# A change to a kernel

A Trainium2 kernel in Tile for eight cores. Each change is traced through the code before it is run; then its result is given, and at the end why.

## The inputs

From the reference program:

~~~python
D_MODEL = 1024
BATCH = 1
SEQ = 512
DEPTH = 1
HEAD_DIM = 64
A_HEADS = 8
A_WIDTH = A_HEADS * HEAD_DIM
DECAY_LORA = 64
ICLR_LORA = 64
GATE_LORA = 160
GN_EPS = 64e-5
B_HEADS = 8
B_WIDTH = B_HEADS * HEAD_DIM
MOBA_BLOCK = 256
MOBA_TOP_K = 3
MOBA_Q_CHUNK = 16
FFN_HIDDEN = ((8 * D_MODEL // 3 + 255) // 256) * 256
RMS_EPS = 1e-6
SHIFT_WIDTH = 3 * A_WIDTH + DECAY_LORA + ICLR_LORA + GATE_LORA
PROJ_WIDTH = SHIFT_WIDTH + 3 * B_WIDTH + 2 * D_MODEL
kernel_name = "hybrid_rwkv7_moba_gated_block"
_drawn_inputs = setup_float32
def setup_float32(seed: int = 0) -> dict:
    key = jax.random.key(0)
    ks = jax.random.split(key, 22)
    L = DEPTH
    f32 = jnp.float32
    def nrm(k, shape, scale):
        return jax.random.normal(k, shape, f32) * scale
    return {
        "x": nrm(ks[0], (BATCH, SEQ, D_MODEL), 1.0),
        "norm_mix_g": 1.0 + nrm(ks[1], (L, D_MODEL), 0.02),
        "w_in": nrm(ks[2], (L, D_MODEL, PROJ_WIDTH), D_MODEL ** -0.5),
        "mu_shift": jax.random.uniform(ks[3], (L, SHIFT_WIDTH), f32),
        "w0": jax.random.uniform(ks[4], (L, A_WIDTH), f32, -6.0, 0.0),
        "w_decay_up": nrm(ks[5], (L, DECAY_LORA, A_WIDTH), 0.5 * DECAY_LORA ** -0.5),
        "a0": nrm(ks[6], (L, A_WIDTH), 0.5),
        "w_iclr_up": nrm(ks[7], (L, ICLR_LORA, A_WIDTH), ICLR_LORA ** -0.5),
        "w_gate_up": nrm(ks[8], (L, GATE_LORA, A_WIDTH), GATE_LORA ** -0.5),
        "k_k": 0.85 + nrm(ks[9], (L, A_WIDTH), 0.05),
        "k_a": 1.0 + nrm(ks[10], (L, A_WIDTH), 0.05),
        "r_k": nrm(ks[11], (L, A_HEADS, HEAD_DIM), 0.1),
        "ln_x_w": 1.0 + nrm(ks[12], (L, A_WIDTH), 0.02),
        "ln_x_b": nrm(ks[13], (L, A_WIDTH), 0.02),
        "w_up_a": nrm(ks[14], (L, A_WIDTH, D_MODEL), A_WIDTH ** -0.5),
        "w_up_b": nrm(ks[15], (L, B_WIDTH, D_MODEL), B_WIDTH ** -0.5),
        "w_o": nrm(ks[16], (L, D_MODEL, D_MODEL), D_MODEL ** -0.5),
        "norm_ffn_g": 1.0 + nrm(ks[17], (L, D_MODEL), 0.02),
        "w_ffn_in": nrm(ks[18], (L, D_MODEL, 2 * FFN_HIDDEN), D_MODEL ** -0.5),
        "w_ffn_out": nrm(ks[19], (L, FFN_HIDDEN, D_MODEL), FFN_HIDDEN ** -0.5),
        "norm_final_g": 1.0 + nrm(ks[20], (D_MODEL,), 0.02),
    }
def setup_float32(seed=0):
    import zlib
    import numpy as np
    out = dict(_drawn_inputs(seed))
    spreads = {}
    factors = {'norm_mix_g': 3.801,
     'w_decay_up': 7.212,
     'k_k': 27.079,
     'k_a': 3.041,
     'ln_x_w': 61.998,
     'ln_x_b': 59.278,
     'norm_ffn_g': 11.659,
     'norm_final_g': 8.763}
    for name, (base, spread) in spreads.items():
        noise = np.random.default_rng([zlib.crc32(name.encode()), seed]).standard_normal(out[name].shape)
        drawn = base * np.exp(spread * noise) if base else spread * noise
        out[name] = __import__('jax').numpy.asarray(drawn.astype(out[name].dtype))
    for name, factor in factors.items():
        out[name] = (out[name] * factor).astype(out[name].dtype)
    return out
def setup_inputs():
    return {k: jnp.asarray(v).astype(jnp.bfloat16) for k, v in setup_float32(0).items()}
~~~

## The kernel

This version passes the check below. Parts that the changes do not touch are left out, as marked.

~~~python
import contextlib
import ml_dtypes
import numpy as np
import concourse.bass as bass
from concourse import mybir
BF = mybir.dt.bfloat16
F = mybir.dt.float32
ALU = mybir.AluOpType
ACT = mybir.ActivationFunctionType
KAPPA = 0.5 * float(np.exp(-0.5))
GROUPS = [list(range(8))]
def input_shard_spec():
    eight = ("core_a", "core_b", "hbm")
    spec = {"x": (None, eight, None), "w_ffn_out": (None, eight, None), "r_k": (None, eight, None)}
    for n in ("w0", "a0", "k_k", "k_a", "ln_x_w", "ln_x_b"):
        spec[n] = (None, eight)
    for n in ("w_decay_up", "w_iclr_up"):
        spec[n] = (None, None, eight)
    return spec
def _consts():
    p = np.arange(128)
    c = {}
    c["ident"] = np.eye(128)
    same = (p[:, None] // 64) == (p[None, :] // 64)
    s, t = p[:, None], p[None, :]
    sc, t6 = p[:, None] % 64, np.arange(64)[None, :]
    tt, ss = p[:, None] % 32, np.arange(32)[None, :]
    lv = []
    for b in (1, 2, 4, 8, 16):
        lv.append((tt // (2 * b) == ss // (2 * b)) & (tt % (2 * b) >= b) & (ss % (2 * b) < b))
    lev1T = (tt // 2 == ss // 2) & (ss % 2 >= 1) & (tt % 2 < 1)
    c["lev01"] = np.concatenate([lv[0], lev1T], 1)
    c["lev"] = np.concatenate(lv[1:], 1)
    c["i32"] = tt == ss
    c["mMD"] = np.concatenate([sc < t6, sc <= t6], 1)
    c["mLE"] = np.concatenate([(sc < 32) & (t6 >= 32), sc <= t6], 1)
    c["neg_qk"] = np.where(p[None, :] > p[:, None], -1e20, 0.0)
    c["neg_kq"] = np.where(p[:, None] > p[None, :], -1e20, 0.0)
    sm = np.zeros((128, 2, 32))
    for k in range(2):
        for q in range(128):
            sm[q, k, k * 16 + q % 16] = 1.0
    c["sumM"] = sm.reshape(128, 64)
    cols, off = {}, 0
    for k, v in c.items():
        cols[k] = (off, v.shape[1])
        off += v.shape[1]
    arr = np.concatenate([np.asarray(v, np.float32) for v in c.values()], 1).astype(ml_dtypes.bfloat16)
    return arr, cols
def kernel(tc, ins, outs):
    nc = tc.nc
    out = outs[0]
    pid = nc.sync.partition_id()
    with contextlib.ExitStack() as st:
# ... lines 55 to 57 left out
        def S(shape, dt=BF, name=None, tag=None, bufs=1):
            cnt[0] += 1
            nm = f"{name or 's'}_{cnt[0]}"
            return sb.tile(shape, dt, name=nm, tag=tag or nm, bufs=bufs)
        BUFS = {"pj": 3, "ch": 4, "tp": 1}
        def PM(tag, shape=(128, 512), dt=F):
            cnt[0] += 1
            return pp.tile(list(shape), dt, name=f"{tag}_{cnt[0]}", tag=tag, bufs=BUFS[tag])
        sync, act, dve, pe, pool = nc.sync, nc.scalar, nc.vector, nc.tensor, nc.gpsimd
        mm = pe.matmul
        def load(dst, src, **kw):
            sync.dma_start(out=dst, in_=src, **kw)
        def colv(ap):
            return ap.rearrange("(p o) -> p o", o=1)
# ... lines 72 to 77 left out
        def C(k):
            o, n = ccol[k]
            return cst[:, o : o + n]
        ident = C("ident")
# ... lines 82 to 84 left out
        w_in = ins["w_in"][0].rearrange("(k p) c -> p k c", p=128)
        def cols(base, n=64):
            return w_in[:, :, bass.ds(pid * n + base, n)]
        wl = S([128, 8, 128], name="wl")
# ... lines 89 to 93 left out
        prf = S([128, 12], F, name="prf")
        pool.memset(prm[:], 0.0)
        mu = ins["mu_shift"][0]
        load(prm[0:64, 0:3], mu[0:1536].rearrange("(a h c) -> h c a", a=3, h=8)[bass.ds(pid, 1)].rearrange("h c a -> (h c) a"), allow_slow_non_contiguous=True)
        load(prm[:, 8:9], colv(mu[1536:1664]))
        for j, n in enumerate(("w0", "a0", "k_k", "k_a")):
            pool.dma_start(out=prm[0:64, 3 + j : 4 + j], in_=colv(ins[n][0]))
        wda = S([128, 64], name="wda")
        load(wda[0:64], ins["w_decay_up"][0])
# ... lines 103 to 106 left out
        dve.memset(dz[:, 0:256], 0.0)
        pool.memset(dz[:, 256:512], 0.0)
        wm = PM("pj")
        def warm(n, cols_=512):
            for _ in range(n):
                mm(wm[:, 0:cols_], dz[:, 0:128], dz[:, 0:cols_], start=True, stop=True)
        warm(7)
        halfneg = S([128, 4], F, name="halfneg")
        pool.memset(halfneg[:], -0.5)
        KA = S([128, 512], name="KA")
        QA = S([128, 512], name="QA")
        mugd = S([128, 2], name="mugd")
        c21 = S([128, 2], F, name="c21")
        rmask = S([128, 256], BF, name="rmask")
        dve.memset(rmask[:], 1.0)
        dve.memset(rmask[:].rearrange("p (c t) -> p c t", t=64)[:, :, 0:1], 0.0)
        dve.memset(KA[64:128, :], 0.0)
        dve.memset(KA[64:65, :], 1.0)
        dve.memset(QA[64:128, :], 0.0)
        dve.memset(QA[96:98, :], 1.0)
        pool.memset(mugd[:], 0.0)
        pool.memset(c21[64:128, :], -0.5)
        Pt = [S([128, 4, 65], BF, name="Pt") for _ in range(2)]
        VB = [S([128, 2, 65], BF, name="VB") for _ in range(2)]
# ... lines 131 to 133 left out
        hT = S([128, 9, 512], name="hT", tag="hT")
# ... lines 135 to 159 left out
        def exchange(dst, src, **pat):
            with tc.collective(replica_groups=GROUPS, shared_outs=[dst], sems=1) as cc:
                (recv,) = cc.sems
                inc = cc.remote_dma_broadcast_einops(dst, src, remote_sem=recv, **pat)
                cc.wait_inc(recv, inc, acquire=[dst])
        exchange(hT[:, 1:9], hTo[:].rearrange("p k t -> p (k t)"), repeat="R p f -> S p R f")
        hTv = hT[:, 1:9].rearrange("p r (k t) -> p k r t", t=64)
        scr = S([1, 8], name="scr")
        pairf = S([128, 128], F, name="pairf")
        pa_ = np.arange(128)
        pairnp = ((pa_[:, None] % 32 == pa_[None, :] % 32) & (pa_[:, None] // 64 == pa_[None, :] // 64)).astype(np.float32)
        pdram = nc.inline_tensor(pairnp, name="pairs")
        load(scr[:], hTo[0:1, 0, 0:8])
        wvv = S([128, 8, 128], name="wvv")
        wqk = S([128, 8, 128], name="wqk")
        load(wvv[:, :, 0:64], cols(1024))
        load(wvv[:, :, 64:128], cols(2848))
        lo = ccol["neg_qk"][0]
        load(cst[:, 128:lo], cdram[:, 128:lo])
        load(wqk[:, :, 0:64], cols(1824))
        load(wqk[:, :, 64:128], cols(2336))
        load(cst[:, lo:], cdram[:, lo:])
        hpv = S([128, 8], name="hpv")
        load(hpv[:], hT[:, bass.ds(pid, 1), :].rearrange("p o (k t) -> p (o k) t", t=64)[:, :, 63], allow_slow_non_contiguous=True)
        pos = np.arange(512)
        al = np.zeros((8, 2, 512), np.float32)
# ... lines 186 to 193 left out
        lnb = S([128, 64], name="lnb")
# ... lines 195 to 225 left out
        for p_ in range(2):
            for h in range(2):
                o = 64 * p_ + 32 * h
                load(gf[o : o + 32, :], ins["norm_final_g"][512 * h : 512 * h + 512].partition_broadcast(32))
        dve.tensor_copy(prf[:], prm[:])
        dve.tensor_copy(prf[64:128, 3:6], prf[0:64, 3:6])
        dve.tensor_copy(prf[64:128, 1:2], prf[0:64, 0:1])
        om = S([128, 12], F, name="om")
        dve.tensor_scalar(om[:], prf[:], -1.0, 1.0, ALU.mult, ALU.add)
        hb = S([128, 2], F, name="hb")
        dve.tensor_scalar(hb[:], prf[:, 3:5], 0.5, None, ALU.mult)
        dve.tensor_scalar(c21[0:64, 0:1], prf[0:64, 6:7], 0.5, None, ALU.mult)
        dve.tensor_scalar(c21[0:64, 1:2], prf[0:64, 6:7], -0.5, 1.0, ALU.mult, ALU.add)
        def proj(ps, w, lohi=(0, 512)):
            r0, r1 = lohi[0] // 64, lohi[1] // 64
            for k in range(8):
                mm(ps[:].rearrange("p (r t) -> p r t", t=64), w[:, k, :], hTv[:, k, r0:r1], start=k == 0, stop=k == 7)
        HS = [(0, 0, 256), (1, 256, 512)]
        H_ = lambda shape, dt, nm: [S(shape, dt, name=nm) for _ in range(2)]
        wa, kr, vv = H_([128, 256], BF, "wa"), H_([128, 256], BF, "kr"), H_([128, 256], BF, "vv")
        twd, thw, tha = H_([64, 256], BF, "twd"), H_([128, 256], F, "thw"), H_([128, 256], BF, "tha")
        cs, kkf, sq = H_([128, 256], F, "cs"), H_([128, 256], BF, "kkf"), H_([64, 256], BF, "sq")
        fac, kb, IP = H_([128, 256], BF, "fac"), H_([128, 256], BF, "kb"), H_([128, 256], BF, "IP")
        kn, KB, KBh = H_([128, 256], BF, "kn"), H_([128, 256], BF, "KB"), H_([128, 256], BF, "KBh")
        ssb, inv = H_([128, 2], F, "ssb"), H_([128, 2], F, "inv")
        AR = H_([128, 2, 2, 128], BF, "AR")
        DG = H_([64, 4, 64], BF, "DG")
        tsw, tsk, tsv = H_([128, 256], F, "tsw"), H_([128, 256], F, "tsk"), H_([128, 256], F, "tsv")
        psw, psk, psv, pwa, pss, pbk = ([None] * 2 for _ in range(6))
        c4 = lambda ap: ap.rearrange("p (c t) -> p c t", t=64)
        i4v = lambda ap: ap.rearrange("p (i c t) -> p i c t", i=2, c=2)
        P4 = lambda n: Pt[n][:].rearrange("p (i c) t -> p i c t", c=2)
        AR5 = lambda n: AR[n][:].rearrange("p i a (c t) -> p i a c t", c=2)
        def half(n):
            return (256 * n, 256 * n + 256)
        def projw(n):
            psw[n] = PM("pj", (128, 256))
            proj(psw[n], wl, half(n))
        def projk(n):
            psk[n] = PM("pj", (128, 256))
            proj(psk[n], wkr, half(n))
        def t_(dst, ps, j, n):
            act.activation(dst[n][:], ps[n][:], ACT.Copy, scale=om[:, j : j + 1])
        def sh_(o, t, ps, j, n):
            dve.scalar_tensor_tensor(o[n][:, 1:256], ps[n][:, 0:255], prf[:, j : j + 1], t[n][:, 1:256], ALU.mult, ALU.add)
            if n == 0:
                dve.tensor_copy(o[0][:, 0:1], t[0][:, 0:1])
            else:
                dve.scalar_tensor_tensor(o[1][:, 0:1], ps[0][:, 255:256], prf[:, j : j + 1], t[1][:, 0:1], ALU.mult, ALU.add)
        def twd_(n):
            act.activation(twd[n][:], wa[n][0:64, :], ACT.Tanh)
        def pwa_(n):
            pwa[n] = [PM("ch", (128, 256)) for _ in range(2)]
            for j, (lw, rh) in enumerate(((wda[0:64], twd[n][:]), (wda[64:128], wa[n][64:128, :]))):
                for o in (0, 64):
                    mm(pwa[n][j][o : o + 64, :], lw, rh, start=True, stop=True, skip_group_check=True)
        def th_(dst, n, j):
            act.activation(dst[n][:], pwa[n][j][:], ACT.Tanh, scale=0.5, bias=hb[:, j : j + 1])
        def kkl(n):
            dve.tensor_scalar(kkf[n][0:64], kr[n][0:64], prf[0:64, 5:6], None, ALU.mult)
            dve.tensor_tensor(sq[n][:], kkf[n][0:64], kkf[n][0:64], ALU.mult)
        def kku(n):
            act.activation(kkf[n][64:128], kr[n][0:64], ACT.Copy, scale=prf[0:64, 5:6])
        def ssq_(n):
            pss[n] = PM("ch", (128, 2))
            for i in range(2):
                mm(pss[n][:, i : i + 1], sq[n][:, 128 * i : 128 * i + 128], onec[0:64, :], start=i == 0, stop=True, skip_group_check=True)
        def ssb_(n):
            dve.tensor_scalar(ssb[n][:], pss[n][:], 1e-24, None, ALU.max)
            pool.tensor_tensor(inv[n][:], ssb[n][:], halfneg[:, 0:2], ALU.pow)
        def plus1(n):
            dve.tensor_scalar(thw[n][:], thw[n][:], 1.0, None, ALU.add)
        def scan_(n):
            dve.tensor_tensor_scan(cs[n][:], rmask[:], thw[n][:], 0.0, ALU.mult, ALU.add)
        def fac_(n):
            pool.tensor_scalar(fac[n][:], tha[n][:], c21[:, 0:1], c21[:, 1:2], ALU.mult, ALU.add)
        def exps(n):
            act.activation(Pt[n][:, :, 1:65], c4(cs[n][:]), ACT.Exp, scale=-KAPPA)
            act.activation(IP[n][:], cs[n][:], ACT.Exp, scale=KAPPA)
        def bc_(n):
            pbk[n] = PM("ch", (128, 256))
            for i in range(2):
                mm(pbk[n][:, 128 * i : 128 * i + 128], inv[n][:, i : i + 1].to_broadcast([128, 128]), identf[:], start=i == 0, stop=True, skip_group_check=True)
        def knAB(n):
            dve.tensor_tensor(kn[n][:], pbk[n][:], kkf[n][:], ALU.mult)
            dve.tensor_tensor(kb[n][0:64], kr[n][0:64], fac[n][0:64], ALU.mult)
            dve.tensor_tensor(AR5(n)[:, :, 0], i4v(kn[n][:]), P4(n)[:, :, :, 0:64], ALU.mult)
            dve.tensor_tensor(kb[n][64:128], kn[n][64:128], fac[n][64:128], ALU.mult)
            dve.tensor_tensor(KB[n][0:64], kb[n][0:64], IP[n][0:64], ALU.mult)
            dve.tensor_tensor(KB[n][64:128], kb[n][64:128], IP[n][64:128], ALU.mult)
        def projv(n, ks):
            if ks[0] == 0:
                psv[n] = PM("pj", (128, 256))
            for k in ks:
                mm(psv[n][:].rearrange("p (r t) -> p r t", t=64), wvv[:, k, :], hTv[:, k, 4 * n : 4 * n + 4], start=k == 0, stop=k == 7)
        psq = []
        def projq(ks):
            if ks[0] == 0:
                psq.append(PM("pj"))
            for k in ks:
                mm(psq[0][:].rearrange("p (r t) -> p r t", t=64), wqk[:, k, :], hTv[:, k], start=k == 0, stop=k == 7)
        R = lambda a_, b_: list(range(a_, b_))
        projw(0)
        t_(tsw, psw, 8, 0)
        sh_(wa, tsw, psw, 8, 0)
        projw(1)
        t_(tsw, psw, 8, 1)
        twd_(0)
        sh_(wa, tsw, psw, 8, 1)
        projk(0)
        pwa_(0)
        t_(tsk, psk, 1, 0)
        sh_(kr, tsk, psk, 1, 0)
        th_(thw, 0, 0)
        projk(1)
        twd_(1)
        pwa_(1)
        th_(tha, 0, 1)
        kkl(0)
        plus1(0)
        t_(tsk, psk, 1, 1)
        th_(thw, 1, 0)
        projv(0, R(0, 3))
        ssq_(0)
        scan_(0)
        ssb_(0)
        fac_(0)
        kku(0)
        sh_(kr, tsk, psk, 1, 1)
        projv(0, R(3, 8))
        projv(1, R(0, 4))
        plus1(1)
        kkl(1)
        exps(0)
        ssq_(1)
        projv(1, R(4, 8))
        bc_(0)
        scan_(1)
        ssb_(1)
        th_(tha, 1, 1)
        fac_(1)
        kku(1)
        t_(tsv, psv, 2, 0)
        exps(1)
        t_(tsv, psv, 2, 1)
        sh_(vv, tsv, psv, 2, 0)
        projq(R(0, 4))
        knAB(0)
        bc_(1)
        knAB(1)
        L01, Lb, XX = [None] * 2, [None] * 2, [None] * 2
        MD, LE = H_([128, 2, 2, 64], BF, "MD"), H_([128, 2, 2, 64], BF, "LE")
        G, KBt, Vt = H_([128, 2, 128], BF, "G"), H_([128, 2, 128], BF, "KBt"), H_([128, 2, 64], BF, "Vt")
        lev = C("lev").rearrange("p (b s) -> p b s", b=4)
        mk = lambda k: C(k).unsqueeze(1).to_broadcast([128, 2, 128])
        def lmat(n):
            pL = PM("ch", (128, 2, 2, 32))
            for a in range(2):
                for i in range(2):
                    for q in range(4):
                        ts = slice(32 * q, 32 * q + 32)
                        tok = slice(128 * i + 32 * q, 128 * i + 32 * q + 32)
                        x_, y_ = AR[n][64:128, i, 0, ts], KB[n][64:128, tok]
                        mm(pL[ts, a, i, :], x_ if a == 0 else y_, y_ if a == 0 else x_, start=(i == 0 and a == 0), stop=True, skip_group_check=True)
            L01[n] = S([128, 2, 2, 32], name="L01")
            dve.tensor_tensor(L01[n][:], pL[:], C("lev01").rearrange("p (a s) -> p a s", a=2).unsqueeze(2).to_broadcast([128, 2, 2, 32]), ALU.mult)
            XX[n] = S([128, 2, 2, 32], name="XX")
            dve.tensor_tensor(XX[n][:].rearrange("p a i s -> p (a i) s"), L01[n][:].rearrange("p a i s -> p (a i) s"), C("i32").unsqueeze(1).to_broadcast([128, 4, 32]), ALU.add)
            Lb[n] = S([128, 4, 2, 32], name="Lb")
            dve.tensor_tensor(Lb[n][:], pL[:, 0].unsqueeze(1).to_broadcast([128, 4, 2, 32]), lev.unsqueeze(2).to_broadcast([128, 4, 2, 32]), ALU.mult)
        WTs = [None] * 2
        def lw(n, b):
            pW = PM("ch", (128, 2, 32))
            for i in range(2):
                for q in range(4):
                    ts = slice(32 * q, 32 * q + 32)
                    mm(pW[ts, i, :], Lb[n][ts, b, i, :], XX[n][ts, 1, i, :], start=i == 0, stop=True, tile_position=(32 * q, 32 * q), skip_group_check=True)
            WTs[n] = S([128, 2, 32], name="WT")
            act.copy(WTs[n][:], pW[:])
        def lx(n, b):
            WT = WTs[n]
            pX = PM("ch", (128, 2, 2, 32))
            for i in range(2):
                for q in range(4):
                    ts = slice(32 * q, 32 * q + 32)
                    mm(pX[ts, 0, i, :], WT[ts, i, :], XX[n][ts, 0, i, :], start=i == 0, stop=True, tile_position=(32 * q, 32 * q), skip_group_check=True)
                    mm(pX[ts, 1, i, :], XX[n][ts, 0, i, :], WT[ts, i, :], start=False, stop=True, tile_position=(32 * q, 32 * q), skip_group_check=True)
            XN = S([128, 2, 2, 32], name="XN")
            dve.tensor_tensor(XN[:], pX[:], XX[n][:], ALU.add)
            XX[n] = XN
        CK = [(slice(0, 64), 0), (slice(64, 128), 1)]
        def mats(n, hp):
            p_ = PM("ch", (128, 2, 2, 64))
            first = True
            for i in range(2):
                for cs_, c in CK:
                    tok = slice(128 * i + 64 * c, 128 * i + 64 * c + 64)
                    mm(p_[cs_, i], KB[n][hp : hp + 64, tok], AR[n][hp : hp + 64, i, :, cs_], start=i == 0, stop=True, skip_group_check=True)
            dst, m = (MD, "mMD") if hp == 0 else (LE, "mLE")
            dve.tensor_tensor(dst[n][:].rearrange("p i a t -> p i (a t)"), p_[:].rearrange("p i a t -> p i (a t)"), mk(m), ALU.mult)
        def aT_(n):
            p_ = PM("tp", (128, 2, 64), BF)
            for i in range(2):
                pe.transpose(p_[:, i, :], AR[n][0:64, i, 0, :], ident[0:64, 0:64])
            act.copy(G[n][:, :, 0:64], p_[:])
        def kbT_(n):
            p_ = PM("tp", (128, 2, 128), BF)
            for i in range(2):
                pe.transpose(p_[:, i, :], KBh[n][:, 128 * i : 128 * i + 128], ident)
            act.copy(KBt[n][:], p_[:])
        def vT_(n):
            p_ = PM("tp", (128, 2, 128), BF)
            for i in range(2):
                pe.transpose(p_[:, i, :], vv[n][:, 128 * i : 128 * i + 128], ident)
            act.copy(Vt[n][:], p_[:, :, 0:64])
            act.copy(VB[n][:, :, 0:64], p_[:, :, 64:128])
        def mv_(n):
            p_ = PM("ch", (128, 2, 64))
            for i in range(2):
                for cs_, c in CK:
                    mm(p_[cs_, i, :], MD[n][cs_, i, 0, :], Vt[n][cs_, i, :], start=i == 0, stop=True, skip_group_check=True)
            act.copy(G[n][:, :, 64:128], p_[:])
        def scaleR(n):
            for hp in (0, 64):
                dve.tensor_tensor(AR5(n)[hp : hp + 64, :, 1], i4v(kr[n][64:128, :]), P4(n)[64:128, :, :, 1:65], ALU.mult)
        def scaleP(n):
            pool.tensor_tensor(c4(KBh[n][:]), c4(KB[n][:]), Pt[n][:, :, 64:65].to_broadcast([128, 4, 64]), ALU.mult)
            pool.tensor_tensor(DG[n][:], ident[0:64, 0:64].unsqueeze(1).to_broadcast([64, 4, 64]), Pt[n][0:64, :, 64:65].to_broadcast([64, 4, 64]), ALU.mult)
        def applyX(n, rhs):
            pz = PM("ch", (128, 2, 128))
            for i in range(2):
                for q in range(4):
                    ts = slice(32 * q, 32 * q + 32)
                    mm(pz[ts, i, :], XX[n][ts, 1, i, :], rhs[ts, i, :], start=i == 0, stop=True, tile_position=(32 * q, 32 * q), skip_group_check=True)
            return pz
        Z0, G2, Z = H_([128, 2, 128], BF, "Z0"), H_([128, 2, 128], BF, "G2"), H_([128, 2, 128], BF, "Z")
        FT, H, GT = H_([64, 2, 2, 64], BF, "FT"), H_([64, 2, 2, 64], F, "H"), H_([64, 2, 128], BF, "GT")
        pY = [None] * 2
        def z0(n):
            pz = applyX(n, G[n])
            act.copy(Z0[n][:], pz[:])
        def g2_(n):
            pg = PM("ch", (128, 2, 128))
            for i in range(2):
                for cs_, c in CK:
                    mm(pg[cs_, i, :], LE[n][cs_, i, 0, :], Z0[n][cs_, i, :], start=i == 0, stop=True, skip_group_check=True)
            dve.tensor_tensor(G2[n][:], pg[:], G[n][:], ALU.add)
        def z1(n):
            pz = applyX(n, G2[n])
            act.copy(Z[n][:], pz[:])
        def trans(n):
            p2 = [PM("ch", (64, 2, 2, 64)) for _ in range(2)]
            for h in range(2):
                p_ = p2[h]
                rs = slice(64 * h, 64 * h + 64)
                for i in range(2):
                    mm(p_[:, 0, i, :], Z[n][rs, i, 0:64], KBt[n][rs, i, 64:128], start=i == 0, stop=True, skip_group_check=True)
                for i in range(2):
                    mm(p_[:, 1, i, :], KBt[n][rs, i, 64:128], Z[n][rs, i, 64:128], start=False, stop=False, skip_group_check=True)
                    mm(p_[:, 1, i, :], KBt[n][rs, i, 0:64], Vt[n][rs, i, :], start=False, stop=True, skip_group_check=True)
            for h in range(2):
                dve.tensor_tensor(FT[n][:, :, h, :], p2[h][:, 0], DG[n][:].rearrange("p (i h) t -> p i h t", h=2)[:, :, h, :], ALU.add)
                act.copy(H[n][:, :, h, :], p2[h][:, 1])
# ... lines 489 to 496 left out
        add = S([128, 4, 64], name="add")
        def step(c):
            n, i, h = c // 4, (c // 2) % 2, c % 2
            pS = PM("ch", (64, 64))
            mm(pS[:], FT[n][:, i, h, :], Sb[:, c, :])
            dve.tensor_tensor(Sb[:, c + 1, :], pS[:], H[n][:, i, h, :], ALU.add)
        def ybase(n):
            pY[n] = PM("ch", (128, 2, 64))
            for i in range(2):
                for cs_, c in CK:
                    mm(pY[n][cs_, i, :], LE[n][cs_, i, 1, :], Z[n][cs_, i, 64:128], start=i == 0, stop=False, skip_group_check=True)
                    mm(pY[n][cs_, i, :], MD[n][cs_, i, 1, :], Vt[n][cs_, i, :], start=False, stop=False, skip_group_check=True)
            pGT = [PM("ch", (64, 2, 64)) for _ in range(2)]
            for i in range(2):
                for cs_, c in CK:
                    mm(pGT[c][:, i, :], Z[n][cs_, i, 0:64], LE[n][cs_, i, 1, :], start=i == 0, stop=True, skip_group_check=True)
            for cs_, c in CK:
                dve.tensor_tensor(GT[n][:, :, cs_], pGT[c][:], AR[n][0:64, :, 1, cs_], ALU.add)
        def ychunk(c):
            n, i, h = c // 4, (c // 2) % 2, c % 2
            rs = slice(64 * h, 64 * h + 64)
            mm(pY[n][rs, i, :], GT[n][:, i, rs], Sb[:, c, :], start=False, stop=True, skip_group_check=True)
        def stats(i):
            py = pY[i // 2][:, i % 2, :]
            dve.bn_stats(st6[:, i, :], py)
            dve.bn_aggr(mv[:, i, :], st6[:, i, :])
            dve.tensor_scalar(ve[:, i : i + 1], mv[:, i, 1:2], 64e-5, None, ALU.add)
            pool.tensor_tensor(rsd[:, i : i + 1], ve[:, i : i + 1], halfneg[:, 0:1], ALU.pow)
            dve.scalar_tensor_tensor(yc[:, i, :], py, mv[:, i, 0:1], lnw[:], ALU.subtract, ALU.mult)
        def yout(i):
            dve.scalar_tensor_tensor(yab[:, i, 0:64], yc[:, i, :], rsd[:, i : i + 1], add[:, i, :], ALU.mult, ALU.add)
        def ytr(i):
            pty = PM("tp", (128, 128), BF)
            pe.transpose(pty[:], yab[:, i, :], ident)
            act.copy(yT[:, 128 * i : 128 * i + 128], pty[:])
        rk = H_([64, 256], BF, "rk")
        bon = S([128, 4], F, name="bon")
        def bonus(n):
            act.copy(rk[n][:], kr[n][64:128, :])
            dve.tensor_tensor(rk[n][:], rk[n][:], kb[n][0:64], ALU.mult)
            pbn = PM("pj", (128, 2))
            for i in range(2):
                mm(pbn[:, i : i + 1], rk[n][:, 128 * i : 128 * i + 128], rkc[:], start=i == 0, stop=True, skip_group_check=True)
            act.copy(bon[:, 2 * n : 2 * n + 2], pbn[:])
            for i in range(2):
                ii = 2 * n + i
                dve.scalar_tensor_tensor(add[:, ii, :], Vt[n][:, i, :], bon[:, ii : ii + 1], lnb[:], ALU.mult, ALU.add)
        mx = S([128, 4], F, name="mx")
        mxb = S([128, 4], name="mxb")
        QB = S([128, 512], name="QB")
        pex, av = [None] * 4, {}
        def qk_():
            act.activation(QA[0:64, :], psq[0][0:64, :], ACT.Copy, scale=0.125)
            act.copy(KA[0:64, :], psq[0][64:128, :])
        def score(i):
            n = 128 * (i + 1)
            pq = PM("pj", (128, n))
            mm(pq[:], QA[0:98, 128 * i : n], KA[0:98, 0:n], start=True, stop=False)
            mm(pq[:, 128 * i : n], ident, C("neg_qk"), start=False, stop=True)
            dve.tensor_reduce(mx[:, i : i + 1], pq[:], mybir.AxisListType.X, ALU.max)
            dve.tensor_scalar(mxb[:, i : i + 1], mx[:, i : i + 1], -1.0, None, ALU.mult)
        def maxrow():
            pmr = PM("pj")
            for i in range(4):
                mm(pmr[64:65, 128 * i : 128 * i + 128], mxb[:, i : i + 1], ident, start=i == 0, stop=True, skip_group_check=True)
            act.copy(QB[64:65, :], pmr[64:65, :])
        def att(j):
            n = 512 - 128 * j
            pk = PM("pj", (128, n))
            mm(pk[:], KA[0:98, 128 * j : 128 * j + 128], QB[0:98, 128 * j : 512], start=True, stop=False)
            mm(pk[:, 0:128], ident, C("neg_kq"), start=False, stop=True)
            pex[j] = S([128, n], name="pexp")
            act.activation(pex[j][:], pk[:], ACT.Exp)
        def pv(j):
            if j == 0:
                av["o"] = PM("pj", (128, 4, 65))
            for i in range(j, 4):
                mm(av["o"][:, i, :], pex[j][:, 128 * (i - j) : 128 * (i - j) + 128], VB[j // 2][:, j % 2, :], start=(i == 0 and j == 0), stop=i == j, skip_group_check=True)
            if j == 3:
                rec = S([128, 4], F, name="rec")
                dve.reciprocal(rec[:], av["o"][:, :, 64])
                dve.tensor_tensor(yab[:, :, 64:128], av["o"][:, :, 0:64], rec[:].unsqueeze(2).to_broadcast([128, 4, 64]), ALU.mult)
        sgT = S([128, 8, 2, 64], name="sgT")
        sgR = S([128, 8, 2, 64], name="sgR")
        pgt = {}
        def gate(j, ks):
            if ks[0] == 0:
                pgt[j] = PM("pj")
            for k in ks:
                mm(pgt[j][:].rearrange("p (r t) -> p r t", t=64), wgt[:, k, j, :], hTv[:, k], start=k == 0, stop=k == 7)
            if ks[-1] == 7:
                th = S([128, 512], name="gth", tag="gth", bufs=2)
                act.activation(th[:], pgt[j][:], ACT.Tanh, scale=0.5)
                pool.tensor_scalar(sgT[:, :, j, :], th[:].rearrange("p (s t) -> p s t", t=64), 0.5, 0.5, ALU.mult, ALU.add)
        def gate_x():
            exchange(sgR[:].rearrange("p r j t -> p r (j t)"), sgT[:].rearrange("p s j t -> p (s j t)"), rearrange="R p (S f) -> S p R f")
        gTo = S([64, 8, 64], name="gTo")
        sgd = S([128, 2, 64], name="sgd")
        def lora():
            pgd = PM("pj", (128, 2, 65))
            first = True
            for m, n in ((0, 128), (1, 32)):
                for k in range(8):
                    lw_ = wgd[:, k, 128 * m : 128 * m + n]
                    mm(pgd[0:n, m, 1:65], lw_, hTo[:, k, :], start=first, stop=k == 7, skip_group_check=True)
                    first = False
                    mm(pgd[0:n, m, 0:1], lw_, hpv[:, k : k + 1], start=False, stop=k == 7, skip_group_check=True)
            mgf = S([128, 2], F, name="mgf")
            omg = S([128, 2], F, name="omg")
            dve.tensor_copy(mgf[:], mugd[:])
            dve.tensor_scalar(omg[:], mugd[:], -1.0, 1.0, ALU.mult, ALU.add)
            for m, n in ((0, 128), (1, 32)):
                tg = S([128, 64], F, name="tg")
                sg_ = S([128, 64], F, name="sg_")
                th = S([128, 64], F, name="thg")
                act.activation(tg[0:n], pgd[0:n, m, 1:65], ACT.Copy, scale=omg[0:n, m : m + 1])
                dve.scalar_tensor_tensor(sg_[0:n], pgd[0:n, m, 0:64], mgf[0:n, m : m + 1], tg[0:n], ALU.mult, ALU.add)
                act.activation(th[0:n], sg_[0:n], ACT.Tanh, scale=0.5)
                dve.tensor_scalar(sgd[0:n, m, :], th[0:n], 0.5, 0.5, ALU.mult, ALU.add)
        def lora2():
            pg_ = PM("pj", (64, 8, 64))
            for r in range(8):
                mm(pg_[:, r, :], wgu[:, 64 * r : 64 * r + 64], sgd[:, 0, :], start=r == 0, stop=False, skip_group_check=True)
                mm(pg_[:, r, :], wgu2[:, 64 * r : 64 * r + 64], sgd[0:32, 1, :], start=False, stop=True, skip_group_check=True)
            act.copy(gTo[:], pg_[:])
        def hi(f, *a):
            with tc.high_priority():
                f(*a)
        def both(f, *a):
            for n in range(2):
                hi(f, n, *a)
        gl = [(j, k) for j in range(2) for k in range(8)]
        def G_(n):
            for _ in range(n):
                j, k = gl.pop(0)
                gate(j, R(k, k + 1))
        lmat(0)
        projq(R(4, 8))
        lmat(1)
        both(lw, 0)
        G_(1)
        qk_()
        both(lx, 0)
        both(scaleP)
        scaleR(0)
        vT_(0)
        G_(2)
        both(lw, 1)
        G_(1)
        both(lx, 1)
        scaleR(1)
        sh_(vv, tsv, psv, 2, 1)
        G_(2)
        both(lw, 2)
        mats(0, 0)
        mats(1, 0)
        pool.tensor_copy(QB[:], QA[:])
        G_(1)
        both(lx, 2)
        vT_(1)
        G_(1)
        both(lw, 3)
        aT_(0)
        aT_(1)
        G_(1)
        mv_(0)
        mv_(1)
        both(lx, 3)
        mats(0, 64)
        mats(1, 64)
        G_(2)
        both(z0)
        kbT_(0)
        G_(2)
        both(g2_)
        kbT_(1)
        score(0)
        G_(1)
        both(z1)
        score(1)
        G_(2)
        gate_x()
        both(trans)
        dve.tensor_copy(Sb[:, 1, :], H[0][:, 0, 0, :])
        step(1)
        score(2)
        ybase(0)
        step(2)
        score(3)
        ybase(1)
        step(3)
        ychunk(1)
        maxrow()
        step(4)
        stats(0)
        ychunk(2)
        ychunk(3)
        att(0)
        step(5)
        stats(1)
        bonus(0)
        att(1)
        step(6)
        ychunk(4)
        ychunk(5)
        stats(2)
        bonus(1)
        ychunk(6)
        ychunk(7)
        stats(3)
        att(2)
        att(3)
        pv(0)
        pv(1)
        pv(2)
        lora()
        pv(3)
        for i in range(4):
            yout(i)
        for i in range(4):
            ytr(i)
        lora2()
        man2.__exit__(None, None, None)
        warm2 = dz
        yR = S([128, 8, 64], name="yR")
        exchange(yR[:], yT[:], rearrange="R p (S f) -> S p R f")
        dve.tensor_tensor(yR[0:64], yR[0:64], gTo[:], ALU.mult)
        pu = [PM("pj", (128, 8, 64)) for _ in range(2)]
        mixT = S([128, 8, 64], name="mixT")
        for q in range(2):
# ... lines 727 to 764 left out
        TG = ("pj", "ch", "pj", "ch", "pj", "ch")
# ... lines 766 to 839 left out
~~~

## The check

Each version is built for the chip and then run in the instruction-level simulator with its race detector on. The run must end, and the outputs must be finite and agree with the reference within bounds. A version can fail by a data race, a semaphore race, a deadlock, NaN or inf, wrong values, a read of memory that it has not written, or a refusal by the build. The simulator fills memory that was never written with NaN and refuses most reads of bytes that still belong to an earlier tile. Tile gives a tile its slot at its first write; tiles of one tag take their slots in the order in which the code first writes them, while other ready work may be reordered; a deadlock over slots is found when the kernel is built.

## Change 1, to the kernel above

~~~diff
--- before.py
+++ after.py
@@ -32,6 +32,8 @@
     c["lev01"] = np.concatenate([lv[0], lev1T], 1)
     c["lev"] = np.concatenate(lv[1:], 1)
     c["i32"] = tt == ss
+    c["shift"] = p[None, :] == p[:, None] + 1
+    c["carry"] = (p[:, None] == 127) & (p[None, :] == 0)
     c["mMD"] = np.concatenate([sc < t6, sc <= t6], 1)
     c["mLE"] = np.concatenate([(sc < 32) & (t6 >= 32), sc <= t6], 1)
     c["neg_qk"] = np.where(p[None, :] > p[:, None], -1e20, 0.0)
@@ -110,7 +112,7 @@
         def warm(n, cols_=512):
             for _ in range(n):
                 mm(wm[:, 0:cols_], dz[:, 0:128], dz[:, 0:cols_], start=True, stop=True)
-        warm(7)
+        warm(6)
         halfneg = S([128, 4], F, name="halfneg")
         pool.memset(halfneg[:], -0.5)
         KA = S([128, 512], name="KA")
@@ -170,9 +172,12 @@
         pairnp = ((pa_[:, None] % 32 == pa_[None, :] % 32) & (pa_[:, None] // 64 == pa_[None, :] // 64)).astype(np.float32)
         pdram = nc.inline_tensor(pairnp, name="pairs")
         load(scr[:], hTo[0:1, 0, 0:8])
-        wvv = S([128, 8, 128], name="wvv")
+        wvv = S([128, 8, 192], name="wvv")
+        wvr = S([128, 8, 64], name="wvr")
+        muv = S([128, 64], name="muv")
         wqk = S([128, 8, 128], name="wqk")
-        load(wvv[:, :, 0:64], cols(1024))
+        load(wvr[:], cols(1024))
+        load(muv[:], mu[bass.ds(pid * 64 + 1024, 64)].partition_broadcast(128))
         load(wvv[:, :, 64:128], cols(2848))
         lo = ccol["neg_qk"][0]
         load(cst[:, 128:lo], cdram[:, 128:lo])
@@ -236,13 +241,15 @@
         dve.tensor_scalar(hb[:], prf[:, 3:5], 0.5, None, ALU.mult)
         dve.tensor_scalar(c21[0:64, 0:1], prf[0:64, 6:7], 0.5, None, ALU.mult)
         dve.tensor_scalar(c21[0:64, 1:2], prf[0:64, 6:7], -0.5, 1.0, ALU.mult, ALU.add)
+        pool.tensor_tensor(wvv[:, :, 128:192], wvr[:], muv[:].unsqueeze(1).to_broadcast([128, 8, 64]), ALU.mult)
+        pool.tensor_tensor(wvv[:, :, 0:64], wvr[:], wvv[:, :, 128:192], ALU.subtract)
         def proj(ps, w, lohi=(0, 512)):
             r0, r1 = lohi[0] // 64, lohi[1] // 64
             for k in range(8):
                 mm(ps[:].rearrange("p (r t) -> p r t", t=64), w[:, k, :], hTv[:, k, r0:r1], start=k == 0, stop=k == 7)
         HS = [(0, 0, 256), (1, 256, 512)]
         H_ = lambda shape, dt, nm: [S(shape, dt, name=nm) for _ in range(2)]
-        wa, kr, vv = H_([128, 256], BF, "wa"), H_([128, 256], BF, "kr"), H_([128, 256], BF, "vv")
+        wa, kr = H_([128, 256], BF, "wa"), H_([128, 256], BF, "kr")
         twd, thw, tha = H_([64, 256], BF, "twd"), H_([128, 256], F, "thw"), H_([128, 256], BF, "tha")
         cs, kkf, sq = H_([128, 256], F, "cs"), H_([128, 256], BF, "kkf"), H_([64, 256], BF, "sq")
         fac, kb, IP = H_([128, 256], BF, "fac"), H_([128, 256], BF, "kb"), H_([128, 256], BF, "IP")
@@ -250,7 +257,7 @@
         ssb, inv = H_([128, 2], F, "ssb"), H_([128, 2], F, "inv")
         AR = H_([128, 2, 2, 128], BF, "AR")
         DG = H_([64, 4, 64], BF, "DG")
-        tsw, tsk, tsv = H_([128, 256], F, "tsw"), H_([128, 256], F, "tsk"), H_([128, 256], F, "tsv")
+        tsw, tsk = H_([128, 256], F, "tsw"), H_([128, 256], F, "tsk")
         psw, psk, psv, pwa, pss, pbk = ([None] * 2 for _ in range(6))
         c4 = lambda ap: ap.rearrange("p (c t) -> p c t", t=64)
         i4v = lambda ap: ap.rearrange("p (i c t) -> p i c t", i=2, c=2)
@@ -281,9 +288,10 @@
                     mm(pwa[n][j][o : o + 64, :], lw, rh, start=True, stop=True, skip_group_check=True)
         def th_(dst, n, j):
             act.activation(dst[n][:], pwa[n][j][:], ACT.Tanh, scale=0.5, bias=hb[:, j : j + 1])
+        def sqa(n):
+            act.activation(sq[n][:], kr[n][0:64], ACT.Square, scale=prf[0:64, 5:6])
         def kkl(n):
             dve.tensor_scalar(kkf[n][0:64], kr[n][0:64], prf[0:64, 5:6], None, ALU.mult)
-            dve.tensor_tensor(sq[n][:], kkf[n][0:64], kkf[n][0:64], ALU.mult)
         def kku(n):
             act.activation(kkf[n][64:128], kr[n][0:64], ACT.Copy, scale=prf[0:64, 5:6])
         def ssq_(n):
@@ -306,18 +314,33 @@
             pbk[n] = PM("ch", (128, 256))
             for i in range(2):
                 mm(pbk[n][:, 128 * i : 128 * i + 128], inv[n][:, i : i + 1].to_broadcast([128, 128]), identf[:], start=i == 0, stop=True, skip_group_check=True)
-        def knAB(n):
+        def knA(n):
             dve.tensor_tensor(kn[n][:], pbk[n][:], kkf[n][:], ALU.mult)
             dve.tensor_tensor(kb[n][0:64], kr[n][0:64], fac[n][0:64], ALU.mult)
+        def knB(n):
+            dve.tensor_tensor(kb[n][64:128], kn[n][64:128], fac[n][64:128], ALU.mult)
             dve.tensor_tensor(AR5(n)[:, :, 0], i4v(kn[n][:]), P4(n)[:, :, :, 0:64], ALU.mult)
-            dve.tensor_tensor(kb[n][64:128], kn[n][64:128], fac[n][64:128], ALU.mult)
-            dve.tensor_tensor(KB[n][0:64], kb[n][0:64], IP[n][0:64], ALU.mult)
-            dve.tensor_tensor(KB[n][64:128], kb[n][64:128], IP[n][64:128], ALU.mult)
-        def projv(n, ks):
-            if ks[0] == 0:
-                psv[n] = PM("pj", (128, 256))
+            dve.tensor_tensor(KB[n][:], kb[n][:], IP[n][:], ALU.mult)
+        Vp = H_([128, 2, 64], BF, "Vp")
+        Vt = H_([128, 2, 64], BF, "Vt")
+        hq = hT[:, 1:9].rearrange("p r (k t) -> p k r t", t=64)
+        def projv(n, i, ks):
+            if i == 0 and ks[0] == 0:
+                psv[n] = PM("pj", (128, 2, 192))
             for k in ks:
-                mm(psv[n][:].rearrange("p (r t) -> p r t", t=64), wvv[:, k, :], hTv[:, k, 4 * n : 4 * n + 4], start=k == 0, stop=k == 7)
+                for h in range(2):
+                    mm(psv[n][64 * h : 64 * h + 64, i, :], hq[:, k, 4 * n + 2 * i + h, :], wvv[:, k, :], start=(i == 0 and k == 0), stop=k == 7, skip_group_check=True)
+        def vp_(n):
+            act.copy(Vp[n][:], psv[n][:, :, 128:192])
+        def vs_(n):
+            for i in range(2):
+                mm(psv[n][:, i, 0:64], C("shift"), Vp[n][:, i, :], start=False, stop=True, skip_group_check=True)
+                if n or i:
+                    prev = Vp[0][:, 1, :] if i == 0 else Vp[n][:, 0, :]
+                    mm(psv[n][:, i, 0:64], C("carry"), prev, start=False, stop=True, skip_group_check=True)
+        def vc_(n):
+            act.copy(Vt[n][:], psv[n][:, :, 0:64])
+            act.copy(VB[n][:, :, 0:64], psv[n][:, :, 64:128])
         psq = []
         def projq(ks):
             if ks[0] == 0:
@@ -340,46 +363,52 @@
         projk(1)
         twd_(1)
         pwa_(1)
+        sqa(0)
+        plus1(0)
+        kkl(0)
+        t_(tsk, psk, 1, 1)
+        projv(0, 0, R(0, 4))
+        ssq_(0)
+        projv(0, 0, R(4, 8))
+        sh_(kr, tsk, psk, 1, 1)
         th_(tha, 0, 1)
-        kkl(0)
-        plus1(0)
-        t_(tsk, psk, 1, 1)
+        ssb_(0)
         th_(thw, 1, 0)
-        projv(0, R(0, 3))
-        ssq_(0)
         scan_(0)
-        ssb_(0)
         fac_(0)
         kku(0)
-        sh_(kr, tsk, psk, 1, 1)
-        projv(0, R(3, 8))
-        projv(1, R(0, 4))
+        sqa(1)
+        projv(0, 1, R(0, 6))
+        bc_(0)
+        projv(0, 1, R(6, 8))
+        kkl(1)
         plus1(1)
-        kkl(1)
         exps(0)
+        th_(tha, 1, 1)
         ssq_(1)
-        projv(1, R(4, 8))
-        bc_(0)
+        projv(1, 0, R(0, 8))
+        ssb_(1)
         scan_(1)
-        ssb_(1)
-        th_(tha, 1, 1)
         fac_(1)
         kku(1)
-        t_(tsv, psv, 2, 0)
+        knA(0)
+        vp_(0)
+        projv(1, 1, R(0, 4))
+        bc_(1)
+        projv(1, 1, R(4, 8))
         exps(1)
-        t_(tsv, psv, 2, 1)
-        sh_(vv, tsv, psv, 2, 0)
-        projq(R(0, 4))
-        knAB(0)
-        bc_(1)
-        knAB(1)
+        knB(0)
+        vs_(0)
+        vp_(1)
+        knA(1)
         L01, Lb, XX = [None] * 2, [None] * 2, [None] * 2
         MD, LE = H_([128, 2, 2, 64], BF, "MD"), H_([128, 2, 2, 64], BF, "LE")
-        G, KBt, Vt = H_([128, 2, 128], BF, "G"), H_([128, 2, 128], BF, "KBt"), H_([128, 2, 64], BF, "Vt")
+        G, KBt = H_([128, 2, 128], BF, "G"), H_([128, 2, 128], BF, "KBt")
         lev = C("lev").rearrange("p (b s) -> p b s", b=4)
         mk = lambda k: C(k).unsqueeze(1).to_broadcast([128, 2, 128])
+        pLs = [None] * 2
         def lmat(n):
-            pL = PM("ch", (128, 2, 2, 32))
+            pL = pLs[n] = PM("ch", (128, 2, 2, 32))
             for a in range(2):
                 for i in range(2):
                     for q in range(4):
@@ -387,6 +416,8 @@
                         tok = slice(128 * i + 32 * q, 128 * i + 32 * q + 32)
                         x_, y_ = AR[n][64:128, i, 0, ts], KB[n][64:128, tok]
                         mm(pL[ts, a, i, :], x_ if a == 0 else y_, y_ if a == 0 else x_, start=(i == 0 and a == 0), stop=True, skip_group_check=True)
+        def lmatv(n):
+            pL = pLs[n]
             L01[n] = S([128, 2, 2, 32], name="L01")
             dve.tensor_tensor(L01[n][:], pL[:], C("lev01").rearrange("p (a s) -> p a s", a=2).unsqueeze(2).to_broadcast([128, 2, 2, 32]), ALU.mult)
             XX[n] = S([128, 2, 2, 32], name="XX")
@@ -433,21 +464,15 @@
             for i in range(2):
                 pe.transpose(p_[:, i, :], KBh[n][:, 128 * i : 128 * i + 128], ident)
             act.copy(KBt[n][:], p_[:])
-        def vT_(n):
-            p_ = PM("tp", (128, 2, 128), BF)
-            for i in range(2):
-                pe.transpose(p_[:, i, :], vv[n][:, 128 * i : 128 * i + 128], ident)
-            act.copy(Vt[n][:], p_[:, :, 0:64])
-            act.copy(VB[n][:, :, 0:64], p_[:, :, 64:128])
         def mv_(n):
             p_ = PM("ch", (128, 2, 64))
             for i in range(2):
                 for cs_, c in CK:
                     mm(p_[cs_, i, :], MD[n][cs_, i, 0, :], Vt[n][cs_, i, :], start=i == 0, stop=True, skip_group_check=True)
             act.copy(G[n][:, :, 64:128], p_[:])
-        def scaleR(n):
-            for hp in (0, 64):
-                dve.tensor_tensor(AR5(n)[hp : hp + 64, :, 1], i4v(kr[n][64:128, :]), P4(n)[64:128, :, :, 1:65], ALU.mult)
+        def scaleR(n, *hps):
+            for hp in hps:
+                pool.tensor_tensor(AR5(n)[hp : hp + 64, :, 1], i4v(kr[n][64:128, :]), P4(n)[64:128, :, :, 1:65], ALU.mult)
         def scaleP(n):
             pool.tensor_tensor(c4(KBh[n][:]), c4(KB[n][:]), Pt[n][:, :, 64:65].to_broadcast([128, 4, 64]), ALU.mult)
             pool.tensor_tensor(DG[n][:], ident[0:64, 0:64].unsqueeze(1).to_broadcast([64, 4, 64]), Pt[n][0:64, :, 64:65].to_broadcast([64, 4, 64]), ALU.mult)
@@ -531,16 +556,18 @@
             act.copy(yT[:, 128 * i : 128 * i + 128], pty[:])
         rk = H_([64, 256], BF, "rk")
         bon = S([128, 4], F, name="bon")
+        bv = S([128, 4, 64], F, name="bv")
         def bonus(n):
-            act.copy(rk[n][:], kr[n][64:128, :])
-            dve.tensor_tensor(rk[n][:], rk[n][:], kb[n][0:64], ALU.mult)
+            pool.tensor_tensor(rk[n][:].rearrange("p (i t) -> p i t", i=2), AR[n][0:64, :, 1, :], KB[n][0:64].rearrange("p (i t) -> p i t", i=2), ALU.mult)
+        def bonus2(n):
             pbn = PM("pj", (128, 2))
             for i in range(2):
                 mm(pbn[:, i : i + 1], rk[n][:, 128 * i : 128 * i + 128], rkc[:], start=i == 0, stop=True, skip_group_check=True)
             act.copy(bon[:, 2 * n : 2 * n + 2], pbn[:])
             for i in range(2):
                 ii = 2 * n + i
-                dve.scalar_tensor_tensor(add[:, ii, :], Vt[n][:, i, :], bon[:, ii : ii + 1], lnb[:], ALU.mult, ALU.add)
+                act.activation(bv[:, ii, :], Vt[n][:, i, :], ACT.Copy, scale=bon[:, ii : ii + 1])
+            pool.tensor_tensor(add[:, 2 * n : 2 * n + 2, :], bv[:, 2 * n : 2 * n + 2, :], lnb[:].unsqueeze(1).to_broadcast([128, 2, 64]), ALU.add)
         mx = S([128, 4], F, name="mx")
         mxb = S([128, 4], name="mxb")
         QB = S([128, 512], name="QB")
@@ -631,90 +658,106 @@
                 j, k = gl.pop(0)
                 gate(j, R(k, k + 1))
         lmat(0)
+        vc_(0)
+        vs_(1)
+        lmatv(0)
+        projq(R(0, 4))
+        knB(1)
+        scaleR(0, 0)
+        lw(0, 0)
         projq(R(4, 8))
         lmat(1)
-        both(lw, 0)
-        G_(1)
+        lx(0, 0)
         qk_()
-        both(lx, 0)
-        both(scaleP)
-        scaleR(0)
-        vT_(0)
+        lmatv(1)
+        vc_(1)
+        scaleR(1, 0)
+        score(0)
+        lw(0, 1)
+        lw(1, 0)
+        scaleR(0, 64)
+        scaleR(1, 64)
+        score(1)
+        lx(0, 1)
+        lx(1, 0)
+        score(2)
+        mats(0, 0)
+        aT_(0)
+        lw(0, 2)
+        lw(1, 1)
         G_(2)
-        both(lw, 1)
-        G_(1)
-        both(lx, 1)
-        scaleR(1)
-        sh_(vv, tsv, psv, 2, 1)
+        scaleP(0)
+        lx(0, 2)
+        lx(1, 1)
+        score(3)
+        mats(1, 0)
+        aT_(1)
+        mv_(0)
+        lw(0, 3)
+        lw(1, 2)
         G_(2)
-        both(lw, 2)
-        mats(0, 0)
-        mats(1, 0)
-        pool.tensor_copy(QB[:], QA[:])
-        G_(1)
-        both(lx, 2)
-        vT_(1)
-        G_(1)
-        both(lw, 3)
-        aT_(0)
-        aT_(1)
-        G_(1)
-        mv_(0)
+        mats(0, 64)
+        scaleP(1)
+        lx(0, 3)
+        lx(1, 2)
         mv_(1)
-        both(lx, 3)
-        mats(0, 64)
-        mats(1, 64)
-        G_(2)
-        both(z0)
         kbT_(0)
         G_(2)
-        both(g2_)
+        bonus(0)
+        maxrow()
+        mats(1, 64)
+        z0(0)
+        lw(1, 3)
+        G_(2)
+        bonus(1)
+        g2_(0)
+        lx(1, 3)
         kbT_(1)
-        score(0)
-        G_(1)
-        both(z1)
-        score(1)
         G_(2)
-        gate_x()
-        both(trans)
+        z1(0)
+        z0(1)
+        att(0)
+        trans(0)
+        g2_(1)
         dve.tensor_copy(Sb[:, 1, :], H[0][:, 0, 0, :])
         step(1)
-        score(2)
+        G_(1)
+        z1(1)
         ybase(0)
         step(2)
-        score(3)
-        ybase(1)
+        att(1)
+        trans(1)
         step(3)
         ychunk(1)
-        maxrow()
+        ybase(1)
         step(4)
-        stats(0)
         ychunk(2)
         ychunk(3)
-        att(0)
+        stats(0)
+        att(2)
+        bonus2(0)
         step(5)
         stats(1)
-        bonus(0)
-        att(1)
+        att(3)
         step(6)
         ychunk(4)
         ychunk(5)
         stats(2)
-        bonus(1)
+        pv(0)
+        bonus2(1)
         ychunk(6)
         ychunk(7)
         stats(3)
-        att(2)
-        att(3)
-        pv(0)
         pv(1)
         pv(2)
-        lora()
         pv(3)
         for i in range(4):
             yout(i)
         for i in range(4):
             ytr(i)
+        G_(5)
+        gate_x()
+        lora()
         lora2()
         man2.__exit__(None, None, None)
         warm2 = dz
~~~

### Trace

1. Hunks in order.
 - `_consts` gains "shift" and "carry", 128 columns each, between "i32" and "mMD".
 - `warm(7)` becomes `warm(6)`, writing tag "pj" tile `wm`.
 - `wvv` grows to 192 columns; `wvr` and `muv` are new, each with a load.
 - Two pool products fill `wvv[:, :, 128:192]` and `wvv[:, :, 0:64]`.
 - `vv` and `tsv` go.
 - `sqa` is new and `sq` leaves `kkl`.
 - `knAB` splits into `knA`/`knB`; `KB` becomes one multiply.
 - `projv` now writes tokens on partitions, PSUM (128, 2, 192); `vp_`, `vs_`, `vc_` are new.
 - The projection sequence is reordered.
 - `lmat` splits into `lmat`/`lmatv`.
 - `vT_` goes; `scaleR` moves to pool with chosen halves.
 - `bonus` splits; `bv` is new.
 - The main call list is rewritten: `both` goes from most calls, `pool.tensor_copy(QB[:], QA[:])` is removed, `gate_x()` moves late.

2. Constants. `C(k)` takes its offset from `ccol`, so the insertion moves every later name consistently. "shift" and "carry" lie between column 128 and `lo = ccol["neg_qk"][0]`, and `load(cst[:, 128:lo], cdram[:, 128:lo])` brings them. Line 72 to 77, which allocates `cst`, is left out; an allocation by the array's width is not visible. One fewer warm matmul changes no value, since each has start=True.

3. Is the weight split the same arithmetic as the old shift? The old index for j=2 is 2*512 + 64*pid, and `mu[bass.ds(pid * 64 + 1024, 64)]` starts there too. Columns 128:192 hold w*mu and 0:64 hold w - w*mu, so the sum of the unshifted part and the shifted part equals (1-mu)*y_t + mu*y_(t-1). The other v columns, 64:128, carried zero mu before and are untouched now. Both pool operands are SBUF, the loads write all of `wvr` and `muv`, and the first product precedes the subtraction that reads it. Algebra holds.

4. PSUM of `projv`. The tile is 2*192*4 = 1536 bytes, inside one 2 KiB bank. First trip i=0, k=0: h=0 has start=True on partitions 0..63, then h=1 has start=True on 64..127. Does the second clear the first? The Trainium skill's PSUM page says a starting matmul clears the bank over the quadrants it writes, so h=0 clears quadrants 0 and 1, h=1 clears 2 and 3. No loss. Middle trip i=0, k=4 accumulates. At i=1, k=0 start is False, but columns 192..383 have clear bits, so it overwrites; the last, i=1, k=7, accumulates. Group rules are kept.

5. `vs_`. Row p of "shift" feeds column p+1, so out[t] gains Vp[t-1]; "carry" sends row 127 of the previous tile to t=0. For n=0,i=0 no carry; n=0,i=1 uses `Vp[0][:, 0, :]`; n=1,i=0 uses `Vp[0][:, 1, :]`; n=1,i=1 uses `Vp[1][:, 0, :]`. start=False adds onto bits set by step 4. `vp_(0)`, `vs_(0)`, `vc_(0)` come in that order, and `vp_(1)` precedes `vs_(1)`. The tile dependencies carry ACT read, PE add, ACT read. `vc_` then writes `Vt` and `VB`, which replaces `vT_` exactly.

6. Slots of "pj" (3). Order of first writes: `wm`, psw0, psw1, psk0, psk1, psv0, psv1, psq, scores. psv0 leaves at `vc_(0)`, before `projq(R(0, 4))`; psv1 and psq are released by `vc_(1)` and `qk_()`. Later, the G_ counts are 2,2,2,2,2,1,5 = 16. pgt[0] closes in the fourth; pgt[1] opens in the fifth and stays to `G_(5)`. While it is held, the att tiles and `bonus2(0)` come one after another and `pv(0)` opens `av["o"]`: pgt[1], av and bonus2(1) make three. No cycle; `lora` first writes after pgt[1]'s last matmul, whose tanh needs no later slot.

7. Slots of "ch" (4). pwa_(0) and pwa_(1) take all four. pss0 gets the slot that `th_(thw, 0, 0)` frees, which is earlier in the code. pbk0 comes after `th_(tha, 0, 1)`; pss1 after `ssb_(0)` and `th_(thw, 1, 0)`. pL0 ends at `lmatv(0)`, before pL1's first write. At the tail pY0 is held to `stats(1)`, pY1 to `stats(3)`; with two long holders the trans pair and the single step tile fit. Nothing waits on something behind it.

8. Engine legality and values of the rest. `scaleR` on pool reads `kr` and `Pt` at 64:128 and writes at 0 or 64: all SBUF, no PSUM operand. `bonus` multiplies AR (r*P) by KB (k*IP); Pt uses scale -KAPPA and IP +KAPPA on the same `cs`, so the factors cancel to r*k. `scaleR(0, 0)` and `knB` stand before `bonus(0)`. `sqa` gives Square(k_k*kr), the same as before up to rounding. lw/lx pairs run b = 0..3 in order for both halves, and each `lw(n, b)` precedes its `lx(n, b)`. `z0(0)` follows `lx(0, 3)`, `z0(1)` follows `lx(1, 3)`.

9. The removed copy. Who writes `QB` now? It is allocated by `QB = S([128, 512], name="QB")`. Its readers: `mm(pk[:], KA[0:98, 128 * j : 128 * j + 128], QB[0:98, 128 * j : 512], ...)` in `att`. Its writers before: `pool.tensor_copy(QB[:], QA[:])`, all 128 partitions, and `act.copy(QB[64:65, :], pmr[64:65, :])` in `maxrow`. The diff deletes the first and no added line names `QB`: `qk_` is unchanged and writes only `QA[0:64]` and `KA[0:64]`, and no memset on QB is printed (the memsets at the top are on KA and QA). Could an unseen line write it? The omitted ranges after the allocation are 727 to 764 and 766 onward, both after every `att` call; the earlier ranges precede the name.

10. Follow it. `maxrow()` writes row 64, columns 0..511. `att(0)` then reads rows 0..97 by 512 columns: rows 0..63 should be the scaled query and rows 65..97 the zero padding and the ones at 96 and 97. Those 97 rows were never written by this kernel. `KA`'s zeros at rows 65..95 do not help, since NaN times zero stays NaN. `att(1)` to `att(3)` read the same rows. The first failing read is on the PE at `att(0)`; every schedule reaches it, as no path writes those bytes.

11. Remaining: `gate_x()` after `G_(5)` follows both gate halves, so `sgT` is full; it remains ahead of the `yR` exchange and of `man2.__exit__`, whose opening is left out.

12. Weighing: steps 2 to 8 and 11 found nothing that fails; steps 9 and 10 give a certain fault, a matmul over 97 rows of `QB` that nothing writes. The forecast is a refused read of unwritten memory at `att(0)`; the same fault could be reported as NaN in the scores if the simulator only propagates its fill.

Verdict before the run: it reads memory that it has not written, or goes out of bounds (chance of passing: 3 in 100).

### Result

The version read memory that it had not written, or went out of bounds.

~~~text
concourse.bass_interp.WorkerFailure: Worker process crashed during simulation: 1 (exit code 1), 2 (exit code 1), 3 (exit code 1), 4 (exit code 1), 5 (exit code 1), 6 (exit code 1), 7 (exit code 1), 8 (exit code 1)
Worker 1 raised RuntimeError: Attempt to read data for sbuf tensor QB_148_537 (id: 136) accessed memory that's partially uninitialized
(The other workers' errors are in this exception's `raised`, and on stderr.)
~~~

## Trying a fix

Step 9 found this fault, and step 10 its reader: `QB_148_537` is `QB = S([128, 512], name="QB")`, written only in row 64 once `pool.tensor_copy(QB[:], QA[:])` went, hence "partially uninitialized". The copy must return between `qk_()`, which completes `QA`, and `maxrow()`, which replaces row 64.

~~~diff
--- before.py
+++ after.py
@@ -670,4 +670,5 @@
         lx(0, 0)
         qk_()
+        pool.tensor_copy(QB[:], QA[:])
         lmatv(1)
         vc_(1)
~~~

The copy writes all 128 rows of `QB` from a finished `QA`; `maxrow()` then overwrites row 64, and every `att` reads rows 0 to 97 after both. It takes no new tile, PSUM slot or semaphore of its own, and both operands are in SBUF. The simulation stopped at this read, so a later fault may still be hidden: wrong values from the rewritten bonus or shifted v path, or a race around the moved `gate_x()`. The recount finds none, which leaves a moderate risk. Chance of passing: 88 in 100.

The patched version passed the check.

The pass confirms that restoring the initialising copy closes the refused read and that no later fault shows in the simulator; the patched version was not run on a chip. It cures the fault and gives up only the change's removal of one Pool copy. "must return" is too strong: `qk_` could have written `QB[0:64]` directly, with the other rows supplied elsewhere. That `qk_()` "completes `QA`" rests partly on the printed memsets of `QA[64:128]`.

## Why change 1 failed

The deciding rule is the checker's, stated under "The check": a read of memory that a version has not written can fail it, as a plain matmul's read of such SBUF does here. Before the change, the Pool copy stood after `qk_()` and before `maxrow()`, so the one-row write replaced part of a tile that was already full.

A chip would be harmed too: the matmul would take whatever SBUF held in the query rows, and the attention would be wrong.

The trace in hindsight. The forecast was right. Steps 9 and 10 decided it, and the message fits them, though it gives no row count and names no instruction.

The count in step 6 stands: the `G_` counts 2,2,2,2,2,1,5 sum to 16, eight gate steps close pgt[0] in the fourth call, and pgt[1] opens in the fifth. Step 1 is loose in two places: the second of its "Two pool products" is a subtraction, as step 3 says, and `both` goes from every call in the list.

Step 2 left the `cst` allocation to unseen lines, and step 9 inferred from the name's scope that the hidden ranges cannot fill `QB` before `att`; the result settles the latter. The pass of the patched version bears out the conclusion of steps 6 and 7 that no slot deadlocks, since the restored copy takes no PSUM slot.

The tail count in step 7 is wrong, though. Two long holders, the pair of `trans` and a step tile would be five tiles for four slots. `trans(1)` stands before `ybase(1)`, so only `pY[0]` is held beside its pair and a step tile, which makes four. When `pY[1]` is opened as well, the pair beside the two holders is `pGT`, which again makes four.

To carry over. When a change deletes a copy that initialised a whole tile, list every remaining writer of that tile by the rows and columns it writes, and compare them with the rows and columns that any later instruction still reads.
